# Attention steps moved later across the token products, with the pooling PSUM, buffer tags and ordered region rearranged to match

A Trainium2 kernel in Tile, reviewed for correctness before it was run.

## The reference

~~~python
import jax, jax.numpy as jnp
from jax import lax
import numpy as np
D_MODEL = 1024
BATCH = 1
SEQ = 256
DEPTH = 2
POOL_WINDOWS = (2, 4, 8, 16)
POOL_GROUPS = len(POOL_WINDOWS)
POOL_GROUP_DIM = D_MODEL // POOL_GROUPS
POOL_WIDTH = POOL_GROUPS * POOL_GROUP_DIM
ATTN_GROUPS = ((128, 1), (512, 4), (2048, 16))
HEADS_PER_GROUP = 4
N_HEADS = HEADS_PER_GROUP * len(ATTN_GROUPS)
HEAD_DIM = D_MODEL // 8
ATTN_WIDTH = N_HEADS * HEAD_DIM
ATTN_OUT = HEADS_PER_GROUP * HEAD_DIM
Q_BLOCK = 64
NEG_INF = -1e30
N_BUCKETS = 32
MAX_DISTANCE = 1024
D_FF = ((8 * D_MODEL // 3 + 255) // 256) * 256
CONV_WIDTH = 3
EPS = 1e-6
SPLITS = [int(s) for s in np.cumsum([POOL_WIDTH, ATTN_WIDTH, ATTN_WIDTH, ATTN_WIDTH, D_MODEL])]
IN_WIDTH = POOL_WIDTH + 3 * ATTN_WIDTH + 2 * D_MODEL
kernel_name = "hybrid_pool_dilated_attn_convffn_encoder"
def _rmsnorm(x, g):
    xf = x.astype(jnp.float32)
    y = xf * lax.rsqrt(jnp.mean(xf * xf, axis=-1, keepdims=True) + EPS)
    return (y * g.astype(jnp.float32)).astype(x.dtype)
def _t5_buckets(rel):
    n = -rel
    half = N_BUCKETS // 2
    ret = (n < 0).astype(np.int32) * half
    n = np.abs(n)
    max_exact = half // 2
    large = max_exact + (np.log(np.maximum(n, 1) / max_exact)
                         / np.log(MAX_DISTANCE / max_exact) * (half - max_exact)).astype(np.int32)
    large = np.minimum(large, half - 1)
    return (ret + np.where(n < max_exact, n, large)).astype(np.int32)
def _centred_mean(u, window):
    S = u.shape[1]
    c = jnp.pad(jnp.cumsum(u.astype(jnp.float32), axis=1), ((0, 0), (1, 0), (0, 0)))
    i = np.arange(S)
    lo = np.clip(i - window // 2, 0, S)
    hi = np.clip(i - window // 2 + window, 0, S)
    count = (hi - lo).astype(np.float32)
    return ((c[:, hi] - c[:, lo]) / count[None, :, None]).astype(u.dtype)
def _dilated_group(q, k, v, bias, window, dilation):
    B, S, H, Dh = q.shape
    half = window // (2 * dilation)
    offs = dilation * np.arange(-half, half + 1)
    pad = half * dilation
    k_pad = jnp.pad(k, ((0, 0), (pad, pad), (0, 0), (0, 0)))
    v_pad = jnp.pad(v, ((0, 0), (pad, pad), (0, 0), (0, 0)))
    t = np.arange(Q_BLOCK)
    scale = HEAD_DIM ** -0.5
    def block(q0):
        pos = q0 + t[:, None] + offs[None, :]
        valid = (pos >= 0) & (pos < S)
        idx = pos + pad
        kb = jnp.take(k_pad, idx, axis=1)
        vb = jnp.take(v_pad, idx, axis=1)
        qb = lax.dynamic_slice_in_dim(q, q0, Q_BLOCK, axis=1)
        logits = jnp.einsum('bqhd,bqkhd->bhqk', qb, kb,
                            preferred_element_type=jnp.float32) * scale
        logits = logits + bias.astype(jnp.float32)[None, :, None, :]
        logits = jnp.where(valid[None, None], logits, NEG_INF)
        lse = jax.nn.logsumexp(logits, axis=-1)
        p = jnp.exp(logits - lse[..., None]).astype(vb.dtype)
        o = jnp.einsum('bhqk,bqkhd->bqhd', p, vb)
        return o, lse
    starts = jnp.arange(S // Q_BLOCK, dtype=jnp.int32) * Q_BLOCK
    o, lse = lax.map(block, starts)
    o = o.transpose(1, 0, 2, 3, 4).reshape(B, S, H, Dh)
    lse = lse.transpose(1, 0, 3, 2).reshape(B, S, H)
    return o, lse
def _token_mixer(xn, w_in, w_pool, pool_scale, w_a, w_b, w_o, rel_bias):
    B, S, _ = xn.shape
    u, q, k, v, g_pool, g_attn = jnp.split(xn @ w_in, SPLITS, axis=-1)
    ug = u.reshape(B, S, POOL_GROUPS, POOL_GROUP_DIM)
    pooled = jnp.stack([_centred_mean(ug[:, :, gi], w) for gi, w in enumerate(POOL_WINDOWS)], axis=2) - ug
    pool_out = jnp.einsum('bsgc,gcd->bsgd', pooled, w_pool).reshape(B, S, POOL_WIDTH) * pool_scale
    q = q.reshape(B, S, N_HEADS, HEAD_DIM)
    k = k.reshape(B, S, N_HEADS, HEAD_DIM)
    v = v.reshape(B, S, N_HEADS, HEAD_DIM)
    outs, lses = [], []
    for gi, (window, dilation) in enumerate(ATTN_GROUPS):
        hs = slice(gi * HEADS_PER_GROUP, (gi + 1) * HEADS_PER_GROUP)
        half = window // (2 * dilation)
        buckets = _t5_buckets(dilation * np.arange(-half, half + 1))
        bias = rel_bias[buckets][:, hs].T
        o_g, lse_g = _dilated_group(q[:, :, hs], k[:, :, hs], v[:, :, hs], bias, window, dilation)
        outs.append(o_g)
        lses.append(lse_g)
    wts = jax.nn.softmax(jnp.stack(lses, axis=0), axis=0)
    attn = jnp.einsum('gbsh,gbshd->bshd', wts, jnp.stack(outs, axis=0).astype(jnp.float32))
    attn_out = attn.astype(xn.dtype).reshape(B, S, ATTN_OUT)
    merged = jax.nn.sigmoid(g_pool) * (pool_out @ w_a) + jax.nn.sigmoid(g_attn) * (attn_out @ w_b)
    return merged @ w_o
def _conv_ffn(xn, w_up, conv_w, conv_b, w_down):
    a, gval = jnp.split(xn @ w_up, 2, axis=-1)
    a = lax.conv_general_dilated(a, conv_w[:, None, :], window_strides=(1,),
                                 padding=((CONV_WIDTH // 2, CONV_WIDTH // 2),),
                                 dimension_numbers=('NWC', 'WIO', 'NWC'),
                                 feature_group_count=D_FF) + conv_b
    return (jax.nn.gelu(a) * gval) @ w_down
def setup_inputs(seed: int = 0) -> dict:
    key = jax.random.key(seed)
    ks = jax.random.split(key, 16)
    f32 = jnp.float32
    def nrm(k, shape, scale):
        return jax.random.normal(k, shape, f32) * scale
    return {
        "x": nrm(ks[0], (BATCH, SEQ, D_MODEL), 1.0),
        "w_in": nrm(ks[1], (DEPTH, D_MODEL, IN_WIDTH), D_MODEL ** -0.5),
        "w_pool": nrm(ks[2], (DEPTH, POOL_GROUPS, POOL_GROUP_DIM, POOL_GROUP_DIM), POOL_GROUP_DIM ** -0.5),
        "pool_scale": 1.0 + nrm(ks[3], (DEPTH, POOL_WIDTH), 0.02),
        "w_a": nrm(ks[4], (DEPTH, POOL_WIDTH, D_MODEL), POOL_WIDTH ** -0.5),
        "w_b": nrm(ks[5], (DEPTH, ATTN_OUT, D_MODEL), ATTN_OUT ** -0.5),
        "w_o": nrm(ks[6], (DEPTH, D_MODEL, D_MODEL), D_MODEL ** -0.5),
        "norm1": 1.0 + nrm(ks[7], (DEPTH, D_MODEL), 0.02),
        "norm2": 1.0 + nrm(ks[8], (DEPTH, D_MODEL), 0.02),
        "w_up": nrm(ks[9], (DEPTH, D_MODEL, 2 * D_FF), D_MODEL ** -0.5),
        "conv_w": nrm(ks[10], (DEPTH, CONV_WIDTH, D_FF), CONV_WIDTH ** -0.5),
        "conv_b": nrm(ks[11], (DEPTH, D_FF), 0.01),
        "w_down": nrm(ks[12], (DEPTH, D_FF, D_MODEL), D_FF ** -0.5),
        "rel_bias": nrm(ks[13], (N_BUCKETS, N_HEADS), 0.2),
        "norm_f": 1.0 + nrm(ks[14], (D_MODEL,), 0.02),
    }
def reference(x, w_in, w_pool, pool_scale, w_a, w_b, w_o, norm1, norm2,
              w_up, conv_w, conv_b, w_down, rel_bias, norm_f):
    h = x
    for layer in range(DEPTH):
        h = h + _token_mixer(_rmsnorm(h, norm1[layer]), w_in[layer], w_pool[layer], pool_scale[layer],
                             w_a[layer], w_b[layer], w_o[layer], rel_bias)
        h = h + _conv_ffn(_rmsnorm(h, norm2[layer]), w_up[layer], conv_w[layer], conv_b[layer], w_down[layer])
    return _rmsnorm(h, norm_f)
_drawn_inputs = setup_inputs
def setup_inputs(seed=0):
    import zlib
    import numpy as np
    out = dict(_drawn_inputs(seed))
    spreads = {}
    factors = {'pool_scale': 4.464,
     'norm1': 3.899,
     'norm2': 2.82,
     'conv_b': 8.0,
     'rel_bias': 3.55,
     'norm_f': 2.887}
    for name, (base, spread) in spreads.items():
        noise = np.random.default_rng([zlib.crc32(name.encode()), seed]).standard_normal(out[name].shape)
        drawn = base * np.exp(spread * noise) if base else spread * noise
        out[name] = __import__('jax').numpy.asarray(drawn.astype(out[name].dtype))
    for name, factor in factors.items():
        out[name] = (out[name] * factor).astype(out[name].dtype)
    return out
~~~

## The kernel before

This version passed the check below.

Parts that the change does not touch are left out, as marked.

~~~python
from contextlib import ExitStack
import numpy as np
import concourse.bass as bass
import concourse.tile as tile
from concourse import mybir
from concourse._compat import with_exitstack
from concourse.masks import make_identity
F32 = mybir.dt.float32
F32R = mybir.dt.float32r
AF = mybir.ActivationFunctionType
ALU = mybir.AluOpType
AX = mybir.AxisListType
PE, ACT, DVE = mybir.EngineType.PE, mybir.EngineType.Activation, mybir.EngineType.DVE
P = 128
D = 1024
S = 256
DEPTH = 2
KD = D // P
HD = 128
HPG = 4
NG = 3
NH = HPG * NG
AW = NH * HD
DFF = 2816
NF = DFF // P
EPS = 1e-6
NEG = -(2.0**100)
WINDOWS = (2, 4, 8, 16)
PAD = 8
C_Q, C_K, C_V, C_GP, C_GA = 1024, 1024 + AW, 1024 + 2 * AW, 1024 + 3 * AW, 2048 + 3 * AW
NT = 5
WARM = ((P,) * 6, (P // 2,), (P, P // 2))
BLOCKS = ((0, 1), (2, 4), (3, 5))
NQ = NF // 4
LAG = 6
HALF_GROUPS = {4: (3, 0), 8: (3, 1), 12: (4, 0), 14: (4, 1)}
HALVES = (slice(0, 512), slice(512, D))
SEGMENTS = (HALVES, (slice(0, 512), slice(512, 768), slice(768, D)))
# ... lines 39 to 58 left out
def _runs(n):
    t = _bias_table()[:32].reshape(32, NT, 256)[:, n]
    runs = []
    for b in range(32):
        places = np.nonzero(t[b])[0]
        if len(places):
            step = int(places[1] - places[0]) if len(places) > 1 else 1
            assert (np.diff(places) == step).all()
            runs.append((b, int(places[0]), len(places), step))
    return runs
def _edge_table():
    rows = []
    for w in WINDOWS:
        h = w // 2
        left = [w / (i + h) for i in range(h)]
        right = [w / (S - i + h) for i in range(S - h + 1, S)]
        rows.append(left + right + [1.0] * (16 - w + 1))
    return np.asarray(rows, np.float32).reshape(1, 64)
class Weights:
    RAW, BUFS, LOOK = 3, 5, 3
    def __init__(self, tc, pool, idle):
        self.tc, self.nc, self.pool, self.idle = tc, tc.nc, pool, idle
        self.loads, self.pieces = [], []
        self.n_loaded, self.n_split, self.n_got = 0, 0, 0
        self.look = self.LOOK
        self.raw, self.split = {}, {}
        self.live = set()
        self.behind, self.later = (), []
        self.last = [None, None]
        self.loads_behind = {}
        self.n_scaled, self.gains = 0, None
    def add(self, src, shape, cuts, tag=None):
        n = len(self.loads)
        self.loads.append((src, shape, tag))
        return [(n, cut, c_shape) for cut, c_shape in cuts]
    def use(self, pieces, slots=()):
        slots = list(slots) + [None] * len(pieces)
        self.pieces += [p + (slot,) for p, slot in zip(pieces, slots)]
    def load(self, upto):
        while self.n_loaded < min(upto, len(self.loads)):
            if self.n_loaded not in self.raw:
                self.load_one(self.n_loaded)
            self.n_loaded += 1
    def load_one(self, n):
        src, shape, tag = self.loads[n]
        if tag is None:
            t = self.pool.tile([P, *shape], F32, tag="raw", bufs=self.RAW, name=f"raw{n}")
        else:
            t = self.idle.tile([P, *shape], F32, tag=tag, name=f"raw{n}")
# ... lines 108 to 112 left out
    def load_by(self, n):
        src, shape, tag = self.loads[self.n_loaded]
        t = self.pool.tile([P, *shape], F32, tag="raw", bufs=self.RAW, name=f"raw{self.n_loaded}")
# ... lines 116 to 118 left out
        for c in range(0, shape[0], step):
            self.nc.sync.dma_start(out=t[:, c : c + step], in_=src[:, c : c + step])
            yield
    def queue_behind(self, insts, n, first=0):
        first = max(first, self.n_split)
        self.later = self.later[-3:] + [(insts, range(first, first + n))]
# ... lines 125 to 144 left out
    def open_next(self):
        nc, i = self.nc, self.n_split
        n, cut, shape, slot = self.pieces[i]
        if slot is None:
            self.live.add(i)
            h, l = (
                self.pool.tile([P, *shape], F32R, tag=tag, bufs=self.BUFS, name=f"{tag}{i}")
                for tag in ("wh", "wl")
            )
        else:
            tag, part, of = (*slot, 0, 1)[:3]
            if part == 0:
                self.shared = self.idle.tile([P, of, 2, *shape], F32R, tag=tag, name=f"{tag}{i}")
# ... lines 158 to 161 left out
        if i >= self.n_scaled:
            def make(n):
                if n == 0:
                    inst = nc.scalar.copy(out=h, in_=src)
                else:
                    inst = nc.vector.tensor_sub(out=l, in0=src, in1=h.bitcast(F32))
                self.last[n] = inst
                return inst
            return [(lambda: make(0), lambda: make(1))]
# ... lines 171 to 182 left out
    def get(self):
        i = self.n_got
        self.n_got += 1
        self._split(i + 1 + self.look)
        return i, self.split[i]
    def after_splits(self):
        queued = ExitStack()
        for inst in self.last:
            queued.enter_context(self.tc.issue_after(inst.ins))
        return queued
# ... lines 193 to 195 left out
def encoder(ctx, tc, x, w_in, w_pool, pool_scale, w_a, w_b, w_o, norm1, norm2, w_up, conv_w,
            conv_b, w_down, rel_bias, norm_f, onehot, edges, out):
    nc = tc.nc
    const = ctx.enter_context(tc.tile_pool(name="const", bufs=1))
    wpool = ctx.enter_context(tc.tile_pool(name="weights", bufs=1))
    big = ctx.enter_context(tc.tile_pool(name="big", bufs=1))
    sm = ctx.enter_context(tc.tile_pool(name="small", bufs=2))
    acc = ctx.enter_context(tc.tile_pool(name="acc", bufs=4, space=bass.MemoryType.PSUM))
    mmp = ctx.enter_context(tc.tile_pool(name="mmp", bufs=4, space=bass.MemoryType.PSUM))
    dram = ctx.enter_context(tc.tile_pool(name="dram", bufs=1, space=bass.MemoryType.DRAM))
    W = Weights(tc, wpool, big)
# ... lines 207 to 218 left out
    def pairs_of_heads(l, r0, base, pairs):
# ... lines 220 to 230 left out
        )
    first_up = []
    for l in range(DEPTH):
        for g in range(NG):
# ... lines 235 to 260 left out
        for c in range(4):
            W.use(rows(w_o[l], c * 256))
        first_up.append((len(W.pieces), len(W.loads)))
        slots = (("v1",), ("ybig",), ("at2",))
        for j in range(2):
# ... lines 266 to 283 left out
    h = const.tile([P, 2, D], F32, name="h")
    xv = x[0].rearrange("(m t) d -> m t d", t=2)
    def gain(src):
        g = sm.tile([P, D], F32, tag="gain", bufs=1, name="gain")
        nc.sync.dma_start(out=g, in_=src.partition_broadcast(P))
        return g
    ident = const.tile([P, P], F32, name="ident")
    mhalf = const.tile([P, 1], F32, name="mhalf")
    gcol = const.tile([P, KD], F32, name="gcol")
    def begin():
        rows8 = sm.tile([KD, P], F32, tag="gain", bufs=1, name="grows")
# ... lines 295 to 311 left out
        ps = mmp.tile([P, P], F32, tag="mm", name="gain_ps")
# ... lines 313 to 315 left out
        ps = mmp.tile([P, P], F32, tag="mm", name="warm_ps")
# ... lines 317 to 321 left out
    prm = const.tile([P, DEPTH, 96], F32, name="prm")
    hps = const.tile([P, DEPTH, 8], F32, name="hps")
    edge = const.tile([P, 4, 16], F32, name="edge")
    def load_params():
        nc.sync.dma_start(out=edge.rearrange("p a b -> p (a b)"), in_=edges[0].partition_broadcast(P))
        for l in range(DEPTH):
            rowst = sm.tile([96, P], F32, tag="s", name="prow")
# ... lines 329 to 331 left out
            pt = mmp.tile([P, 512], F32, tag="mm", name="prm_ps")
# ... lines 333 to 335 left out
    bt = const.tile([P, HPG, NT * P], F32, name="bt")
    def build_bias():
        rbt = sm.tile([HPG, NG, 32], F32, tag="rb", bufs=1, name="rbt")
        fsb = big.tile([HPG, NT, 256], F32, tag="m2", name="fsb")
# ... lines 340 to 356 left out
        fd = dram.tile([1, HPG * NT * 256], F32, name="fd")
# ... lines 358 to 363 left out
        b = bt[:, hh]
        (pstep, pn), _ = b.ap
        blocks, first = (-2 * P, 4 * P - 1) if t == 0 else (-3 * P, 5 * P - 1)
        return bass.AP(b.tensor, b.offset + first, [[pstep, pn], [blocks, 2], [-1, 256]])
    class Norm:
        def __init__(self, fin, ahead=None):
            self.fin, self.ahead = fin, ahead
            self.xn = big.tile([P, 2, D], F32, tag="xn", name="xn")
            self.ss = [sm.tile([P, 4], F32, tag="ss", name="ss") for _ in range(2)]
        def add(self, t, n, cc, ps=None):
            ss = self.ss[t]
            if ps is not None:
                nc.vector.tensor_add(out=h[:, t, cc], in0=ps, in1=h[:, t, cc])
            junk = sm.tile([P, 512], F32, tag="s", name="junk")
            nc.scalar.activation(
                junk[:, 0 : cc.stop - cc.start], h[:, t, cc], AF.Square, scale=D**-0.5,
                accum_out=ss[:, n : n + 1],
            )
            if self.ahead is not None:
                nc.vector.tensor_mul(out=self.xn[:, t, cc], in0=h[:, t, cc], in1=self.ahead[:, cc])
            if n == 0:
                nc.gpsimd.tensor_scalar_add(ss[:, 3:4], ss[:, 0:1], EPS)
            else:
                nc.gpsimd.tensor_add(out=ss[:, 3:4], in0=ss[:, 3:4], in1=ss[:, n : n + 1])
            if cc.stop == D:
                r = sm.tile([P, 1], F32, tag="rstd", name="rstd")
                nc.gpsimd.tensor_tensor(out=r, in0=ss[:, 3:4], in1=mhalf, op=ALU.pow)
                return lambda: self.fin(t, r, self.xn[:, t, :])
            return None
    def to_channels(x2, psum, g):
        tag = "acc" if psum is acc else "mm"
        def fin(t, r, xn):
            for n in range(4):
                cc = slice(n * 256, (n + 1) * 256)
                nc.vector.scalar_tensor_tensor(
                    out=xn[:, cc], in0=h[:, t, cc], scalar=r[:, 0:1], in1=g[:, cc],
                    op0=ALU.mult, op1=ALU.mult,
                )
            for n in range(2):
                pt = psum.tile([P, 4, P], F32, tag=tag, name="xt_ps")
                ks = slice(4 * n, 4 * n + 4)
                for k in range(4):
                    c0 = (4 * n + k) * P
                    nc.tensor.transpose(pt[:, k, :], xn[:, c0 : c0 + P], ident)
                oh, ol = (x2[:, ks, part, t, :] for part in (0, 1))
                last = [
                    nc.scalar.copy(out=oh, in_=pt),
                    nc.vector.tensor_sub(out=ol, in0=pt, in1=oh.bitcast(F32)),
                ]
                if n == 0:
                    yield
            if t == 1:
                W.queue_behind(last, 6)
        return fin
    ov = out[0].rearrange("(m t) d -> m t d", t=2)
    def store(t, r, xn):
        nc.vector.tensor_scalar_mul(xn[:, 0:512], xn[:, 0:512], r[:, 0:1])
        nc.sync.dma_start(out=ov[:, t, 0:512], in_=xn[:, 0:512])
        nc.scalar.mul(out=xn[:, 512:], in_=xn[:, 512:], mul=r[:, 0:1])
        nc.sync.dma_start(out=ov[:, t, 512:], in_=xn[:, 512:])
        yield
    class LastNorm(Norm):
        def add(self, t, n, cc, ps):
            if not (t and cc.stop == D):
                return super().add(t, n, cc, ps)
            ss = self.ss[t]
            junk = sm.tile([P, 512], F32, tag="s", name="junk")
            nc.scalar.activation(
                junk[:, 0 : D - cc.start], ps, AF.Square, scale=D**-0.5, accum_out=ss[:, n : n + 1]
            )
            nc.vector.tensor_mul(out=self.xn[:, t, cc], in0=ps, in1=self.ahead[:, cc])
            r = sm.tile([P, 1], F32, tag="rstd", name="rstd")
            nc.gpsimd.tensor_add(out=ss[:, 3:4], in0=ss[:, 3:4], in1=ss[:, n : n + 1])
            nc.gpsimd.tensor_tensor(out=r, in0=ss[:, 3:4], in1=mhalf, op=ALU.pow)
            return lambda: self.finish(t, r, self.xn[:, t, :])
        def finish(self, t, r, xn):
            first, rest = HALVES
            nc.vector.tensor_scalar_mul(xn[:, rest], xn[:, rest], r[:, 0:1])
            nc.sync.dma_start(out=ov[:, t, rest], in_=xn[:, rest])
            nc.scalar.mul(out=xn[:, first], in_=xn[:, first], mul=r[:, 0:1])
            nc.scalar.dma_start(out=ov[:, t, first], in_=xn[:, first])
            yield
    turns = {"rest": False}
    def two_sums(x2, nk, *chunks):
        wide, rests = ([(c, k, kind) for c in chunks for k in range(nk)] for kind in (True, False))
        first = rests if turns["rest"] else wide
        last = wide if turns["rest"] else rests
        for steps in (first, last):
            for (ps, wh, wl), k, kind in steps:
                out, w, x = (ps, wh, x2[:, k]) if kind else (ps[:, 1], wl, x2[:, k, 0])
                nc.tensor.matmul(
                    out, w(k), x, start=(steps is first and k == 0),
                    stop=(steps is last and k == nk - 1), skip_group_check=turns["rest"],
                )
        turns["rest"] = not turns["rest"]
    ready = []
    def proj(x2, n=1):
        if not ready:
            pieces = [W.get() for _ in range(n)]
            ps = [mmp.tile([P, 2, S], F32, tag="mm", name="proj_ps") for _ in range(n)]
            two_sums(
# ... lines 465 to 478 left out
    def add_up(out, sums):
        nc.scalar.copy(out=out, in_=sums[1])
        nc.vector.tensor_add(out=out, in0=sums[0], in1=out)
    def row_mm(ps, ah, al, wh, wl, first, last, on):
        nc.tensor.matmul(ps, ah, wh, start=first, stop=False, skip_group_check=on)
        nc.tensor.matmul(ps, ah, wl, start=False, stop=False, skip_group_check=on)
        nc.tensor.matmul(ps, al, wh, start=False, stop=last, skip_group_check=on)
    def residual_mm(parts, n, done, hold=4, fill=None, whole=False):
        ps = [[acc.tile([P, 512], F32, tag="acc", name="res_ps") for _ in range(2)] for _ in range(2)]
# ... lines 488 to 491 left out
        for k in range(n):
# ... lines 493 to 503 left out
            else:
                held.append((i, part))
            yield
        if whole:
            cc = SEGMENTS[1][-1]
            rest = mmp.tile([P, D - cc.start], F32, tag="mm", name="res2_ps")
            nc.vector.tensor_add(out=rest, in0=ps[1][1][:, cc.start - 512 :], in1=h[:, 1, cc])
        then, half = None, None
        for t in range(2):
            for m, cc in enumerate(SEGMENTS[t]):
                c, c0 = divmod(cc.start, 512)
                res = ps[t][c][:, c0 : c0 + cc.stop - cc.start]
                if c0:
                    if whole:
                        res = rest
                    else:
                        nc.vector.tensor_add(out=h[:, t, cc], in0=res, in1=h[:, t, cc])
                        res = mmp.tile([P, cc.stop - cc.start], F32, tag="mm", name="res2_ps")
                for j, (i, part) in enumerate(held):
                    one(part, res, t, cc, c0 != 0 and j == 0 and not whole, j == hold - 1, whole and t * c == 1)
                if half:
                    run(half)
# ... lines 526 to 544 left out
    def v_tile():
        return acc.tile([P, 512], F32, tag="acc", name="v_ps")
    def v_sum(ps, x2, t, n, piece, last=3):
        _, (wh, wl) = piece
        passes = [(0, wh, 0), (0, wl, 0), (1, wh, 0), (0, wh, 1), (0, wl, 1), (1, wh, 1)]
        for m, (part, w, j) in enumerate(passes):
            nc.tensor.matmul(
                ps, x2[:, 2 * n + j, part, t, :], w[:, j, :], start=(n + m == 0),
                stop=(n == last and m == 5),
            )
    def by_tokens(x2, n, at_once=1, then=None, ps=None, begin=0, end=None,
                  ahead=None):
        if ps is None:
            ps = [mmp.tile([P, 512], F32, tag="mm", name="t_ps") for _ in range(2)]
# ... lines 559 to 570 left out
    def to_chunks(rows, y, z, parts):
        turned = nc.vector.transpose(out=y.rearrange("p q c j -> p c q j"), in_=rows)
        d = dram.tile([P, 4, P], F32, tag="turned", bufs=4, name="turned")
# ... lines 574 to 582 left out
    def cross(rows, y, z, name, after=None):
# ... lines 584 to 586 left out
        d = dram.tile([2 * P, 4, P], F32, tag=name, bufs=2, name=name)
# ... lines 588 to 596 left out
    def two_parts(tag, name):
        return big.tile([P, KD, 2, 2, P], F32R, tag=tag, name=name)
    def begin_values_of_x():
        more = begin()
        W.gains = gcol
        raw_x = [
            big.tile([P, KD, 2, P], F32R, tag=tag, name=name) for tag, name in (("xn", "xuh"), ("q1", "xul"))
        ]
        xuh, xul = raw_x
        ss = [sm.tile([P, 4], F32, tag="ss", name="ss") for _ in range(2)]
        rs = [sm.tile([P, 1], F32, tag="rstd", name="rstd") for _ in range(2)]
        def turn_x(ts, c0, n):
            ks = slice(c0, c0 + n)
            pt = mmp.tile([P, n, len(ts), P], F32, tag="mm", name="xt_ps")
# ... lines 611 to 622 left out
        def square(t, n):
            cc = HALVES[n]
            junk = sm.tile([P, 512], F32, tag="p", bufs=3, name="junk")
# ... lines 626 to 639 left out
        def whole(n, tag):
            ks = slice(4 * n, 4 * n + 4)
            f = big.tile([P, 4, 2, P], F32, tag=tag, name="xu")
# ... lines 643 to 646 left out
        def split(k):
            if k % 2 == 0:
                pieces.append(W.n_split)
                chunks[k], chunks[k + 1] = W.open_next()
            return chunks[k]
        def product(t, k, kind):
            wh, wl = W.split[pieces[k // 2]]
            a, w = {"hh": (xuh, wh), "lh": (xul, wh), "hl": (xuh, wl)}[kind]
            first = k == 0 and kind == "hh"
            last = k == KD - 1 and kind == ("lh" if t else "hl")
            return nc.tensor.matmul(ps[t], a[:, k, t, :], w[:, k % 2, :], start=first, stop=last)
        def both(k):
            hi, lo, _ = split(k)
            hi()
            return lo()
        def products(*steps):
            for t, k, kinds in steps:
                for kind in kinds:
                    last = product(t, k, kind)
            return last
        every = ("hh", "lh", "hl")
        keep = turn_x((0,), 0, 2)
# ... lines 669 to 699 left out
        products((1, 4, every), (0, 5, every))
        f0 = whole(0, "q0")
        both(6)
        products((1, 5, every), (0, 6, every))
        both(7)
        products((1, 6, every), (0, 7, every))
        f1 = whole(1, "k0")
        pe = products((1, KD - 1, ("hh", "hl", "lh")))
        W.load(6)
        W.n_got = W.n_split
        for _ in range(4):
            for hi, lo, *_ in W.open_next():
                act, dve = hi(), lo()
        W.queue_behind((act, dve, pool), 4)
        return rs, raw_x, (f0, f1), ps, pe
    def first_values(rs, raw_x, fs, done, pe, keep_values):
        xuh, xul = raw_x
        x2 = two_parts("x", "x2")
        rows = mmp.tile([P, 2, P], F32, tag="mm", name="r_ps")
# ... lines 719 to 749 left out
    for l in range(DEPTH):
        vh = big.tile([P, 2, 512], F32R, tag="v0", name="vh")
        vl = big.tile([P, 2, 512], F32R, tag="gates", name="vl")
        v = big.tile([P, 2, 2 * 512], F32, tag="v1", name="v")
# ... lines 754 to 786 left out
                bias = build_bias()
                next(bias)
        pl2 = [
            big.tile([P, KD // 2, 2, 2, P], F32R, tag=tag, name="pl2") for tag in ("ybig", "xn")
        ]
        pooled = {}
        for gi in range(3, -1, -1):
            w = WINDOWS[gi]
            u = sm.tile([P, 2, S + 2 * PAD], F32, tag="u", name="u")
            nc.vector.memset(u[:, :, 0:PAD], 0.0)
            nc.vector.memset(u[:, :, PAD + S :], 0.0)
            for j in range(2):
                if l == 0 and (gi, j) == (1, 0):
                    with tc.issue_after(W.last_load.ins):
                        next(bias)
                add_up(in_order(u[:, j, PAD : PAD + S]), [halves(a) for a in proj(x2, 1 + (l > 0))])
            cur, n = u, S + 2 * PAD
            sh = 1
            while sh < w:
                nxt = sm.tile([P, 2, S + 2 * PAD], F32, tag="us", name="us")
                n -= sh
                nc.vector.tensor_add(
                    out=nxt[:, :, 0:n], in0=cur[:, :, 0:n], in1=cur[:, :, sh : sh + n]
                )
                cur = nxt
                sh *= 2
            hw = w // 2
            o = PAD - hw
            e = edge[:, gi, 0:hw].unsqueeze(1).to_broadcast([P, 2, hw])
            nc.vector.tensor_mul(out=cur[:, :, o : o + hw], in0=cur[:, :, o : o + hw], in1=e)
            if hw > 1:
                e = edge[:, gi, hw : w - 1].unsqueeze(1).to_broadcast([P, 2, hw - 1])
                r = slice(o + S - hw + 1, o + S)
                nc.vector.tensor_mul(out=cur[:, :, r], in0=cur[:, :, r], in1=e)
            pd = sm.tile([P, 2, S], F32, tag="us", name="pd")
            nc.vector.scalar_tensor_tensor(
                out=pd, in0=cur[:, :, o : o + S], scalar=1.0 / w, in1=u[:, :, PAD : PAD + S],
                op0=ALU.mult, op1=ALU.subtract,
            )
            both = pl2[gi // 2][:, gi % 2 * 2 : gi % 2 * 2 + 2]
            ph, pl = both[:, :, 0], both[:, :, 1]
            pd = pd.rearrange("p k (m t) -> p k t m", t=2)
            nc.scalar.copy(out=ph, in_=pd)
            nc.vector.tensor_sub(out=pl, in0=pd, in1=ph.bitcast(F32))
            pooled[gi] = both
        def pool_out(po2):
            for j in range(2):
                i, (wh, wl) = W.get()
                for gg in range(2):
                    for oc in range(2):
                        ps = mmp.tile([P, 2, S], F32, tag="mm", name="pool_ps")
                        cc = slice(oc * P, (oc + 1) * P)
                        two_sums(
                            pooled[2 * j + gg], 2,
                            (ps, lambda k: wh[:, 2 * gg + k, cc], lambda k: wl[:, 2 * gg + k, cc]),
                        )
                        c = 4 * j + 2 * gg + oc
                        sc = hps[:, l, c : c + 1]
                        po = sm.tile([P, 2, P], F32, tag="u", name="po")
                        nc.scalar.mul(out=po, in_=halves(ps[:, 1]), mul=sc)
                        nc.vector.scalar_tensor_tensor(
                            out=po, in0=halves(ps[:, 0]), scalar=sc, in1=po, op0=ALU.mult, op1=ALU.add
                        )
                        nc.scalar.copy(out=po2[:, c, 0], in_=po)
                        nc.vector.tensor_sub(out=po2[:, c, 1], in0=po, in1=po2[:, c, 0].bitcast(F32))
                    if gg:
                        W.free(i)
                    yield
        q = big.tile([P, 2, 4, 2, P], F32, tag="q1", name="q")
        kk = big.tile([P, 2, 2 * 4, 4, 32], F32, tag="k1", name="k")
        probs, turned, ptiles = {}, {}, {}
        def scores(hh):
            pss, rest = [], []
            ql, kl = (lows[hh // 2][:, j, hh % 2] for j in range(2))
            for t in range(2):
                ps = acc.tile([P, 512], F32, tag="acc", name="s_ps")
                for m, (a, b) in enumerate(((qh[:, hh], kh[:, hh]), (qh[:, hh], kl), (ql, kh[:, hh]))):
                    nc.tensor.matmul(
                        ps[:, 0:256], a[:, t, :], b.rearrange("p t m -> p (t m)"),
                        start=(m == 0), stop=(m == 2),
                    )
                for g in (1, 2):
                    c = 2 * (g - 1) + hh % 2
                    nc.tensor.matmul(
                        ps[:, 128 + g * 128 : 256 + g * 128], q[:, hh // 2, c, t, :],
                        kk[:, hh // 2, 4 * t : 4 * t + 4, c, :], start=True, stop=True,
                    )
                pss.append(ps)
            for t in range(2):
                s = sm.tile([P, 512], F32, tag="s", name="s")
                nc.vector.scalar_tensor_tensor(
                    out=s.rearrange("p (a b) -> p a b", a=2),
                    in0=pss[t].rearrange("p (a b) -> p a b", a=2),
                    scalar=HD**-0.5, in1=bias_of(t, hh), op0=ALU.mult, op1=ALU.add,
                )
                nm = sm.tile([P, 1], F32, tag="nm", name="nm")
                nc.vector.tensor_reduce(out=nm, in_=s, axis=AX.X, op=ALU.max, negate=True)
                z = sm.tile([P, 1], F32, tag="z", name="z")
                p = sm.tile([P, 512], F32, tag="p", bufs=3, name="p")
                nc.scalar.activation(p, s, AF.Exp, bias=nm[:, 0:1], accum_out=z)
                rest.append((p, z))
            for t, (p, z) in enumerate(rest):
                rz = sm.tile([P, 1], F32, tag="rz", name="rz")
                nc.vector.reciprocal(rz, z)
                nc.vector.tensor_scalar(
                    out=p, in0=p, scalar1=rz[:, 0:1], scalar2=0.5, op0=ALU.mult, op1=ALU.mult
                )
                probs[hh, t] = p
        def start_turn(hh):
            y = sm.tile([P, 2, 4, 4, 32], F32, tag="gain", bufs=1, name="turning")
            turned[hh] = turned_p[:, hh % 2]
            cross([probs[hh, t] for t in range(2)], y, turned[hh], "turning")
        def turn(hh):
            z = turned[hh]
            pth = sm.tile([P, 2, 2, P], F32R, tag="pth", bufs=1, name="pth")
            ptl = sm.tile([P, 2, 2, P], F32R, tag="us", name="ptl")
            hi, lo = (p.rearrange("p c t (a j) -> p (t a) c j", j=32) for p in (pth, ptl))
            nc.scalar.copy(out=hi, in_=z[:, :, 0:2])
            nc.vector.tensor_sub(out=lo, in0=z[:, :, 0:2], in1=hi.bitcast(F32))
            ptiles[hh] = pth, ptl, z
        def weigh(hh):
            pth, ptl, pt = ptiles[hh]
            ps = acc.tile([P, 2, P], F32, tag="acc", name="o_ps")
            for kc in range(2):
                c = slice(hh * P, (hh + 1) * P)
                for m, (a, b) in enumerate(((vh, pth), (vh, ptl), (vl, pth))):
                    nc.tensor.matmul(ps, a[:, kc, c], b[:, kc], start=(kc + m == 0), stop=False)
            for g in (1, 2):
                hd = (g - 1) * HPG + hh
                for t in range(2):
                    nc.tensor.matmul(
                        ps[:, t, :], v[:, t, hd * P : (hd + 1) * P], pt[:, 4 * t : 4 * t + 4, 1 + g, :],
                        start=False, stop=(g == 2 and t == 1),
                    )
            oh, ol = at2[:, hh, 0], at2[:, hh, 1]
            nc.scalar.copy(out=oh, in_=ps)
            nc.vector.tensor_sub(out=ol, in0=ps, in1=oh.bitcast(F32))
        def parts(which):
            hi = (qh, kh)[which]
            for half in range(2):
                a = kk[:, 1 - which, :, 2 * half : 2 * half + 2].rearrange("p a c j -> p c a j")
                h_, l_ = (
                    b.rearrange("p c t (a j) -> p c (t a) j", j=32)
                    for b in (hi[:, 2 * half : 2 * half + 2], lows[half][:, which])
                )
                nc.scalar.copy(out=h_, in_=a)
                nc.vector.tensor_sub(out=l_, in0=a, in1=h_.bitcast(F32))
        def bring(half):
            a = tmp[:, 0].rearrange("p (a c j) -> p c a j", a=8, c=4)
            nc.scalar.copy(out=q[:, half].rearrange("p c t (a j) -> p c (t a) j", j=32), in_=a)
        steps = {
            9: ((parts, 0),),
            13: ((parts, 1),),
            17: ((bring, 0),),
            21: ((scores, 0), (start_turn, 0)),
            24: ((scores, 1), (start_turn, 1)),
            25: ((bring, 1),),
            28: ((turn, 0),),
            29: ((weigh, 0), (scores, 2), (start_turn, 2)),
            30: ((turn, 1),),
            31: ((weigh, 1), (scores, 3), (start_turn, 3)),
            36: ((turn, 2),),
            37: ((weigh, 2),),
            38: ((turn, 3),),
            39: ((weigh, 3), (W.load_one, first_up[l][1])),
        }
        places = iter(range(40))
        def step():
            for f, hh in steps.pop(next(places), ()):
                f(hh)
        in_order_of_source = ExitStack()
        in_order_of_source.enter_context(tc.manual_schedule(engines={PE, ACT, DVE}))
        W.look = W.LOOK + 1
        tmp = big.tile([P, 2, 1024], F32, tag="at2", name="qk_rows")
        po2 = None
        for n in range(6):
            block, which = divmod(n, 2)
            if n == 1:
                po2 = two_parts("m2", "po2")
            ps = by_tokens(x2, 4, then=step, ahead=pool_out(po2) if n == 1 else None)
            y = tmp[:, 1].rearrange("p (t q c j) -> p t q c j", t=2, q=4, c=4)
            if n in (2, 4):
                z = tmp[:, 0].rearrange("p (a c j) -> p a c j", a=8, c=4)
            else:
                z = kk[:, (1, 0, None, 0, None, 1)[n]]
            cross(ps, y, z, "crossing")
            if n == 1:
                highs = big.tile([P, 2, HPG, 2, P], F32R, tag="xn", name="highs")
                qh, kh = highs[:, 0], highs[:, 1]
                lows = [
                    big.tile([P, 2, 2, 2, P], F32R, tag=f"{tag}0", name="lows") for tag in "qk"
                ]
                turned_p = big.tile([P, 2, 2 * 4, 4, 32], F32, tag="ybig", name="turned_p")
        at2 = big.tile([P, HPG, 2, 2, P], F32R, tag="at2", name="at2")
        pa = []
        for n in range(2):
            ps = by_tokens(po2, 4, then=step)
            pa.append(big.tile([P, 2, 512], F32, tag=("q0", "k0")[n], name="pa"))
            for t in range(2):
                nc.scalar.copy(out=pa[n][:, t], in_=ps[t])
        def gate(tag):
            ps = by_tokens(x2, 4, then=step if steps else None)
            th = big.tile([P, 2, 512], F32, tag=tag, name="gates")
            for t in range(2):
                nc.scalar.activation(th[:, t], ps[t], AF.Tanh, scale=0.5)
            return th
        for n in range(2):
            th = gate("q1")
            for t in range(2):
                nc.vector.scalar_tensor_tensor(
                    out=pa[n][:, t], in0=th[:, t], scalar=1.0, in1=pa[n][:, t],
                    op0=ALU.add, op1=ALU.mult,
                )
        assert not steps
        W.look = W.LOOK
        in_order_of_source.close()
        g2 = gain(norm2[l])
        m2 = big.tile([P, 2, KD, 2, P], F32R, tag="m2", name="m2")
        mh, ml = m2[:, 0], m2[:, 1]
        piece, load = first_up[l]
        made = None
        turned_rows = big.tile([P, 2, 2, 4, 4, 32], F32, tag="xn", name="turned")
        for n, cc in enumerate(HALVES):
            th = gate("gates")
            ps = by_tokens(at2, 2, 2)
            ks = slice(4 * n, 4 * n + 4)
            y = turned_rows[:, n]
            z = big.tile([P, 2, 4, 4, 32], F32, tag=("q1", "v0")[n], name="merged")
            for t in range(2):
                with tc.issue_after((turning if t else made[1]).ins) if n + t else ExitStack():
                    nc.vector.scalar_tensor_tensor(
                        out=th[:, t], in0=th[:, t], scalar=1.0, in1=ps[t], op0=ALU.add, op1=ALU.mult
                    )
                    nc.vector.tensor_add(out=th[:, t], in0=th[:, t], in1=pa[n][:, t])
                turning, there, made = to_chunks(
                    th[:, t], y[:, t], z[:, t], (mh[:, ks, t], ml[:, ks, t])
                )
                if n and t == 0:
                    W.loads_behind[load + 1] = there
                    W.queue_behind(made, 2, piece + 2)
            if n == 0:
                W.queue_behind((turning,), 1)
                W.loads_behind.update({load - 2: there, load - 1: there})
                W.queue_behind(made, 5, piece - 5)
            else:
                W.loads_behind[load + 2] = there
                W.queue_behind((turning,), 5, piece - 5)
        x2 = two_parts("x", "x2")
        norm = Norm(to_channels(x2, acc, g2))
        entry = []
        def begin_mlp():
            ps, held = v_tile(), [W.get() for _ in range(4)]
            for n in range(3):
                v_sum(ps, x2, 0, n, held[n])
            entry.extend((held, ps))
            return lambda: v_sum(ps, x2, 0, 3, held[3])
        run(residual_mm(lambda k: (mh[:, k], ml[:, k]), KD, norm.add, fill=begin_mlp))
        g1 = gain(norm1[l + 1] if l + 1 < DEPTH else norm_f)
        acth, actl = (
            [
                big.tile([P, n, 2, P], F32R, tag=f"{tag}{j}", name=f"act{tag}{j}")
                for j, n in enumerate((HPG, NH - HPG))
            ]
            for tag in "qk"
        )
        acts = {}
        zg = big.tile([P, 2, 8, 4, 32], F32, tag="v1", name="zg")
        zga = big.tile([P, 2, 8, 4, 32], F32, tag="xn", name="zga")
        z_of = [zg[:, 0], zg[:, 1], zga[:, 0]]
        za = zga[:, 1]
        def to_z(ps, z, after):
            y = big.tile([P, 2, 4, 4, 32], F32, tag="v0", name="crossing")
            cross(ps, y, z, "crossing", after)
        def of_chunk(z, i):
            return z[:, :, i].rearrange("p (t a) j -> p t a j", t=2)
        def by_halves(n):
            ps = by_tokens(x2, 4, end=2)
            yield
            by_tokens(x2, 4, ps=ps, begin=2)
            to_z(ps, z_of[n % 3], W.last[1])
            yield
        held, ps0 = entry
# ... lines 1069 to 1075 left out
        def up(f):
            w0, w1, w2, b = (prm[:, l, j * NF + f : j * NF + f + 1] for j in range(4))
            a = sm.tile([P, S], F32, tag="u", name="a")
# ... lines 1079 to 1086 left out
            y = sm.tile([P, S], F32, tag="s", name="y")
# ... lines 1088 to 1095 left out
            g = sm.tile([P, 2, P], F32, tag="p", bufs=3, name="g")
# ... lines 1097 to 1099 left out
            y2 = sm.tile([P, S], F32, tag="us", name="y2")
# ... lines 1101 to 1147 left out
        if l + 1 < DEPTH:
            x2 = two_parts("x", "x2")
            late["norm"] = Norm(to_channels(x2, mmp, g1))
        else:
            late["norm"] = LastNorm(store, g1)
        run(down)
_INS = ['x', 'w_in', 'w_pool', 'pool_scale', 'w_a', 'w_b', 'w_o', 'norm1', 'norm2', 'w_up', 'conv_w',
        'conv_b', 'w_down', 'rel_bias', 'norm_f']
_OUTS = [((1, S, D), 'float32')]
def kernel(**inputs):
# ... lines 1158 to 1164 left out
    for name, a in given.items():
        arrays[f"in_{name}_dram"] = a
        args.append(
            nc.dram_tensor(f"in_{name}_dram", a.shape, mybir.dt.from_np(a.dtype), kind="ExternalInput").ap()
        )
    for i, (shape, dtype) in enumerate(_OUTS):
        dt = mybir.dt.from_np(np.dtype(dtype))
        args.append(nc.dram_tensor(f"out_{i}_dram", shape, dt, kind="ExternalOutput").ap())
# ... lines 1173 to 1178 left out
~~~

## The change

The change delays the score, turn and weigh steps of the attention so that they meet their DRAM crossings later and PE waits less. It spreads them over 44 places instead of 40. The source-ordered region now covers the first attention gate, and the pooling products accumulate in the `acc` PSUM pool instead of `mmp`. The tags of the second `pa` tile and the attention gates are exchanged to fit the later use of `lows`, and one weight split is queued behind the first half of the channel transposes.

~~~diff
--- before.py
+++ after.py
@@ -410,8 +410,10 @@
                     nc.scalar.copy(out=oh, in_=pt),
                     nc.vector.tensor_sub(out=ol, in0=pt, in1=oh.bitcast(F32)),
                 ]
                 if n == 0:
+                    if t == 0:
+                        W.queue_behind(last, 1)
                     yield
             if t == 1:
                 W.queue_behind(last, 6)
         return fin
@@ -833,9 +835,9 @@
             for j in range(2):
                 i, (wh, wl) = W.get()
                 for gg in range(2):
                     for oc in range(2):
-                        ps = mmp.tile([P, 2, S], F32, tag="mm", name="pool_ps")
+                        ps = acc.tile([P, 2, S], F32, tag="acc", name="pool_ps")
                         cc = slice(oc * P, (oc + 1) * P)
                         two_sums(
                             pooled[2 * j + gg], 2,
                             (ps, lambda k: wh[:, 2 * gg + k, cc], lambda k: wl[:, 2 * gg + k, cc]),
@@ -937,21 +939,21 @@
         steps = {
             9: ((parts, 0),),
             13: ((parts, 1),),
             17: ((bring, 0),),
-            21: ((scores, 0), (start_turn, 0)),
-            24: ((scores, 1), (start_turn, 1)),
-            25: ((bring, 1),),
-            28: ((turn, 0),),
-            29: ((weigh, 0), (scores, 2), (start_turn, 2)),
-            30: ((turn, 1),),
-            31: ((weigh, 1), (scores, 3), (start_turn, 3)),
-            36: ((turn, 2),),
-            37: ((weigh, 2),),
-            38: ((turn, 3),),
-            39: ((weigh, 3), (W.load_one, first_up[l][1])),
+            24: ((scores, 0), (start_turn, 0)),
+            26: ((scores, 1), (start_turn, 1)),
+            27: ((bring, 1),),
+            31: ((turn, 0), (scores, 2)),
+            32: ((weigh, 0), (start_turn, 2)),
+            33: ((turn, 1), (scores, 3)),
+            34: ((weigh, 1), (start_turn, 3)),
+            39: ((turn, 2),),
+            40: ((weigh, 2),),
+            41: ((turn, 3),),
+            42: ((weigh, 3), (W.load_one, first_up[l][1])),
         }
-        places = iter(range(40))
+        places = iter(range(44))
         def step():
             for f, hh in steps.pop(next(places), ()):
                 f(hh)
         in_order_of_source = ExitStack()
@@ -980,9 +982,9 @@
         at2 = big.tile([P, HPG, 2, 2, P], F32R, tag="at2", name="at2")
         pa = []
         for n in range(2):
             ps = by_tokens(po2, 4, then=step)
-            pa.append(big.tile([P, 2, 512], F32, tag=("q0", "k0")[n], name="pa"))
+            pa.append(big.tile([P, 2, 512], F32, tag=("q0", "gates")[n], name="pa"))
             for t in range(2):
                 nc.scalar.copy(out=pa[n][:, t], in_=ps[t])
         def gate(tag):
             ps = by_tokens(x2, 4, then=step if steps else None)
@@ -996,19 +998,20 @@
                 nc.vector.scalar_tensor_tensor(
                     out=pa[n][:, t], in0=th[:, t], scalar=1.0, in1=pa[n][:, t],
                     op0=ALU.add, op1=ALU.mult,
                 )
-        assert not steps
-        W.look = W.LOOK
-        in_order_of_source.close()
-        g2 = gain(norm2[l])
         m2 = big.tile([P, 2, KD, 2, P], F32R, tag="m2", name="m2")
         mh, ml = m2[:, 0], m2[:, 1]
         piece, load = first_up[l]
         made = None
         turned_rows = big.tile([P, 2, 2, 4, 4, 32], F32, tag="xn", name="turned")
         for n, cc in enumerate(HALVES):
-            th = gate("gates")
+            th = gate("k0")
+            if n == 0:
+                assert not steps
+                W.look = W.LOOK
+                in_order_of_source.close()
+                g2 = gain(norm2[l])
             ps = by_tokens(at2, 2, 2)
             ks = slice(4 * n, 4 * n + 4)
             y = turned_rows[:, n]
             z = big.tile([P, 2, 4, 4, 32], F32, tag=("q1", "v0")[n], name="merged")
~~~

## The check

The check is the build for the chip, then a run in the instruction-level simulator with its race detector on. The run must end, and the outputs must be finite and agree with the reference within bounds. The ways it can end:

A. it passes
B. a data race: two accesses to the same memory (SBUF, PSUM or DRAM) that nothing orders, a PSUM bank conflict among them
C. a semaphore race: a wait that different increments can meet, or an increment or clear that is not ordered with a wait and can change what the wait sees
D. deadlock or hang: instructions wait on each other for ever, whether the build finds the cycle, the simulator stops, or the run times out
E. NaN or inf turns up in an output or on the way
F. wrong values: finite, but they differ from the reference by more than the check allows
G. a read of memory that was never written or still holds another tile's data, or an access out of bounds
H. the build refuses the kernel: no space, an operand or instruction that the hardware rules do not allow, or a check of the builder such as low-precision accumulation
I. the chip stops the program with an error

## The review, before the run

**Step count.** Each `by_tokens(..., 4, then=step)` takes four places. Six q/k products use 0–23, the two `po2` products 24–31, the two `gate("q1")` calls 32–39, and the first `gate("k0")` 40–43. That is 44 calls for `range(44)`. The last key is 42, so `assert not steps` holds, and the second attention gate gets `then=None`.

**Tag "gates" (least trusted).** Pool `big` has `bufs=1`, so the tag has one slot.
- Its first owner in a layer is `vl = big.tile([P, 2, 512], F32R, tag="gates", name="vl")`.
- Every `weigh` reads it, through `(vl, pth)`. The weighs are now at places 32, 34, 40 and 42, so `vl` is released only after place 42.
- The new owner is `pa[1]`, through `tag=("q0", "gates")[n]`. Its first write is `nc.scalar.copy(out=pa[n][:, t], in_=ps[t])`, right after the second `po2` product, that is after place 31.

All of this lies inside `tc.manual_schedule(engines={PE, ACT, DVE})`, so ACT keeps source order. The chain is:
1. The ACT copy into `pa[1]` needs the slot, hence the release of `vl`, hence `weigh(3)` at 42.
2. `weigh(1)` needs `pth` from `turn(1)` at 33, and `weigh(3)` needs `turn(3)` at 41.
3. Those turns begin with `nc.scalar.copy(out=hi, in_=z[:, :, 0:2])` on ACT, which the source places after the `pa[1]` copy.

ACT therefore waits for work that sits behind it in its own order. `weigh(0)` can still run, since `turn(0)` is at 31 ahead of the copy, but `weigh(1)` cannot. Closing the ordered region after the first gate is too late to help. The old version had no such cycle: `pa[1]` took "k0", whose `lows[1]` was last read by `scores(3)` at 31. The "gates" slot was next written only after `weigh(3)` at 39.

**Tag "k0".** The new gate writes it after place 43. `lows[1]` is last read by `scores(3)` at 33. Safe.

**Tag "q0".** `pa[0]` is written after 27. `lows[0]` is last read by `scores(1)` at 26. Safe.

**Tag "q1".** `q` is last read at 33 and the first `gate("q1")` writes after 35. Safe.

**Tags "xn", "m2", "at2".** `highs` is last read at 33, before `turned_rows`. `po2` is last read by the product ending at 31, before `m2`. `tmp` is last read by `bring(1)` at 27, before `weigh(0)` writes `at2` at 32. Safe.

**`tmp[:, 0]` and `kk`.** `bring(0)` at 17 precedes the n=4 crossing after 19. `bring(1)` at 27 precedes `scores(2)` at 31. `parts(1)` at 13 precedes the n=3 crossing into `kk[:, 0]`. Safe.

**Small rings.** `pth` has one slot; `turn(1)` at 33 follows `weigh(0)` at 32, and `turn(3)` at 41 follows `weigh(2)` at 40. `p` has three slots; `start_turn(2)` at 32 reads its pair before `scores(3)` at 33 makes the next. `turned_p[:, 0]` is refilled at 32 after `weigh(0)` in source.

**PSUM.** `pool_ps` is 2 KiB per partition, one bank, in `acc` with four slots. The pooling runs beside the n=1 product, long before the scores at 24. Start and stop flags in `two_sums` are unchanged, and readers are ACT and DVE only. No collision or accumulation fault is visible.

**Weights.** `W.look` stays at 4 for one more gate. Five pieces fit `BUFS = 5`, and the oldest was consumed earlier in source. The extra `queue_behind(last, 1)` appears to add only same-engine edges from earlier to later instructions, which makes no cycle by itself; part of that class is not shown.

**Numerics and shapes.** Both exchanged tiles are `[P, 2, 512]` four-byte tiles, and the arithmetic is unchanged.

The slot cycle is independent of data and should appear when the kernel is built.

A 5%, B 1%, C 0.5%, D 90%, E 0.5%, F 1%, G 1%, H 0.7%, I 0.3%

Forecast: D

## The result

The version deadlocked.

~~~text
DeadlockException: Deadlock detected!
Tile raw32_1745 (needed by I-1746, InstDMACopy from kernel.py::111) is waiting for a slot of tag 'raw' of pool 'weights' (bufs=3); all of that tag's slots are held by raw29_1544, raw30_1578, raw31_1653.
Tile pa_1644 (needed by I-1645, InstTensorCopy from kernel.py::988) is waiting for a slot of tag 'gates' of pool 'big' (bufs=1); all of that tag's slots are held by vl_84.
Tile v182_2256 (needed by I-2257, InstTensorCopy from kernel.py::165) is waiting for a slot of tag 'v1' of pool 'big' (bufs=1); all of that tag's slots are held by v_85.
Tile ybig83_2261 (needed by I-2262, InstTensorCopy from kernel.py::165) is waiting for a slot of tag 'ybig' of pool 'big' (bufs=1); all of that tag's slots are held by turned_p_1055.
If the tiles on a line above must be live at the same time, raise bufs= for their tag or give some of them another tag.
  line 1176, in kernel: with tile.TileContext(nc) as tc:
~~~

## The repair

A later version passed the same check. Against the failing version:

~~~diff
--- before.py
+++ after.py
@@ -930,28 +930,33 @@
                 h_, l_ = (
                     b.rearrange("p c t (a j) -> p c (t a) j", j=32)
                     for b in (hi[:, 2 * half : 2 * half + 2], lows[half][:, which])
                 )
                 nc.scalar.copy(out=h_, in_=a)
                 nc.vector.tensor_sub(out=l_, in0=a, in1=h_.bitcast(F32))
         def bring(half):
             a = tmp[:, 0].rearrange("p (a c j) -> p c a j", a=8, c=4)
             nc.scalar.copy(out=q[:, half].rearrange("p c t (a j) -> p c (t a) j", j=32), in_=a)
+        pa, pa_ps = [], []
+        def keep_pa(n):
+            pa.append(big.tile([P, 2, 512], F32, tag=("q0", "k0")[n], name="pa"))
+            for t in range(2):
+                nc.scalar.copy(out=pa[n][:, t], in_=pa_ps[n][t])
         steps = {
-            9: ((parts, 0),),
-            13: ((parts, 1),),
-            17: ((bring, 0),),
+            11: ((parts, 0),),
+            15: ((parts, 1),),
+            19: ((bring, 0),),
             24: ((scores, 0), (start_turn, 0)),
             26: ((scores, 1), (start_turn, 1)),
-            27: ((bring, 1),),
+            28: ((bring, 1),),
             31: ((turn, 0), (scores, 2)),
             32: ((weigh, 0), (start_turn, 2)),
-            33: ((turn, 1), (scores, 3)),
+            33: ((turn, 1), (scores, 3), (keep_pa, 1)),
             34: ((weigh, 1), (start_turn, 3)),
             39: ((turn, 2),),
             40: ((weigh, 2),),
             41: ((turn, 3),),
             42: ((weigh, 3), (W.load_one, first_up[l][1])),
         }
         places = iter(range(44))
         def step():
             for f, hh in steps.pop(next(places), ()):
@@ -974,24 +979,22 @@
             cross(ps, y, z, "crossing")
             if n == 1:
                 highs = big.tile([P, 2, HPG, 2, P], F32R, tag="xn", name="highs")
                 qh, kh = highs[:, 0], highs[:, 1]
                 lows = [
                     big.tile([P, 2, 2, 2, P], F32R, tag=f"{tag}0", name="lows") for tag in "qk"
                 ]
                 turned_p = big.tile([P, 2, 2 * 4, 4, 32], F32, tag="ybig", name="turned_p")
         at2 = big.tile([P, HPG, 2, 2, P], F32R, tag="at2", name="at2")
-        pa = []
         for n in range(2):
-            ps = by_tokens(po2, 4, then=step)
-            pa.append(big.tile([P, 2, 512], F32, tag=("q0", "gates")[n], name="pa"))
-            for t in range(2):
-                nc.scalar.copy(out=pa[n][:, t], in_=ps[t])
+            pa_ps.append(by_tokens(po2, 4, then=step))
+            if n == 0:
+                keep_pa(n)
         def gate(tag):
             ps = by_tokens(x2, 4, then=step if steps else None)
             th = big.tile([P, 2, 512], F32, tag=tag, name="gates")
             for t in range(2):
                 nc.scalar.activation(th[:, t], ps[t], AF.Tanh, scale=0.5)
             return th
         for n in range(2):
             th = gate("q1")
             for t in range(2):
@@ -999,19 +1002,19 @@
                     out=pa[n][:, t], in0=th[:, t], scalar=1.0, in1=pa[n][:, t],
                     op0=ALU.add, op1=ALU.mult,
                 )
         m2 = big.tile([P, 2, KD, 2, P], F32R, tag="m2", name="m2")
         mh, ml = m2[:, 0], m2[:, 1]
         piece, load = first_up[l]
         made = None
         turned_rows = big.tile([P, 2, 2, 4, 4, 32], F32, tag="xn", name="turned")
         for n, cc in enumerate(HALVES):
-            th = gate("k0")
+            th = gate("gates")
             if n == 0:
                 assert not steps
                 W.look = W.LOOK
                 in_order_of_source.close()
                 g2 = gain(norm2[l])
             ps = by_tokens(at2, 2, 2)
             ks = slice(4 * n, 4 * n + 4)
             y = turned_rows[:, n]
             z = big.tile([P, 2, 4, 4, 32], F32, tag=("q1", "v0")[n], name="merged")
~~~

## Which parts matter

Each of these was run through the same check:

- only the part of the repair at lines 939 to 948 (from `steps = {`) of the failing version: was refused by the build ("IndexError: list index out of range /   line 995, in gate: ps = by_tokens(x2, 4, then=step if steps else None) /   line 571, in by_tokens: then()")
- only the part of the repair at lines 1008 to 1008 (from `th = gate("k0")`) of the failing version: deadlocked, as before
- the repair without its part at lines 983 to 988 (from `pa = []`) of the failing version: was refused by the build ("IndexError: list index out of range /   line 995, in gate: ps = by_tokens(x2, 4, then=step if steps else None) /   line 571, in by_tokens: then()")
- the repair without its part at lines 1008 to 1008 (from `th = gate("k0")`) of the failing version: deadlocked ("DeadlockException: Deadlock detected! / Tile gain_2420 (needed by I-2421, InstDMACopy from kernel.py::288) is waiting for a slot of tag 'gain' (without tag= or offset=, a tile's tag is its name) of pool 'small' (bufs=1); all of that tag's slots are held by gain_1989. / Tile gates_1985 (needed by I-1986, InstActivation from kernel.py::996) is waiting for a slot of tag 'k0' of pool 'big' (bufs=1); all of that tag's slots are held by pa_1738.")

## Why

**The fault.** Tag `gates` of pool `big` has one slot (`bufs=1`). In code order its owners in the printed lines of a layer are:

1. `vl = big.tile([P, 2, 512], F32R, tag="gates", name="vl")`, at the top of the layer.
2. `pa[1]`, through `tag=("q0", "gates")[n]`. Its first write is `nc.scalar.copy(out=pa[n][:, t], in_=ps[t])`, after the second `po2` product, that is after place 31.

The last reader of `vl` is `weigh(3)`, through `(vl, pth)`, and the new table puts it at place 42. So the copy that needs the slot stands in the source before the last reads of the tile that holds it. The message shows this pair: `pa_1644`, needed by the copy at line 988, waits for `gates`, held by `vl_84`. Of the two trips of the `pa` loop, only `n == 1` uses that tag.

The wait closes into a cycle because `tc.manual_schedule(engines={PE, ACT, DVE})` keeps ACT in source order:

- The `pa[1]` copy needs the matmuls of `weigh(3)` that read `vl` to finish.
- `weigh(3)` needs `pth` from `turn(3)`, at place 41.
- `turn(3)` begins with `nc.scalar.copy(out=hi, in_=z[:, :, 0:2])` on ACT, behind the `pa[1]` copy.

**The other lines of the message.** `v_85` and `turned_p_1055` are both read by the weighs, so the waits for `v1` and `ybig` follow from the same stop. The `raw` wait fits splits held up behind the stopped engines, but the listing does not prove it.

**The repair.** It restores the old tags: `pa` takes `("q0", "k0")[n]` and the later gates use `gate("gates")`. The next writer of `vl`'s slot is then the gate that spans places 40 to 43. Its activations come after `weigh(3)` at 42.

With `pa[1]` back on `k0`, the earlier owner is `lows[1]`, last read by `scores(3)`, now at 33. `(keep_pa, 1)` therefore puts the copy at place 33, after that read. This is a cure: on both exchanged tags, the new owner is now written after the old owner's last read in code order.

**What the runs decide.**

- Line 1008 alone still deadlocks, because `pa[1]` still claims `gates` early.
- The repair without line 1008 also deadlocks, on `k0`. In code order, `pa_1738` is written at place 33, then the gates of the `HALVES` loop want the slot. `pa[1]` is last read in the `n == 1` trip, by the add with `in1=pa[n][:, t]`. That add also needs that trip's `th`, which takes the same slot after the first trip's. Hence both tag changes are needed together.
- The two runs with `IndexError` stop because `keep_pa` reads `pa_ps`, which the old `pa` loop, still in place there, does not fill. They show only that `keep_pa` and the loop that fills `pa_ps` belong together.

**Not settled.** A plain return of the two tags, with the `pa[1]` copy left after place 31, was not run. It would wait for `scores(3)`, two places later but on PE. Whether PE could get there depends partly on omitted lines.

The moves of `parts`, `bring(0)` and `bring(1)` to 11, 15, 19 and 28 touch no `gates` slot. No run tests them apart from the hunk that holds `keep_pa`.

The later attention places, `pool_ps` in `acc`, `W.queue_behind(last, 1)` and the later close of the ordered region all stay in the passing version. So none of them is the fault. By the code, `pa[1]` on `gates` would meet the same cycle under the old table too, where `turn(3)` and `weigh(3)` at 38 and 39 also come after 31; the later places moved the last read of `lows[1]` past the copy, which is what the exchange of tags answered.

## On a chip

The build refuses the program, so nothing reaches a chip. Issued in this order with these waits, ACT would wait on a release that needs its own later copy, an unsatisfiable set of waits of the kind that "Debugging Trainium Hangs" in the Trainium skill gives as a cause of hangs; without the slot wait, the copy would overwrite `vl` before `weigh(1)` to `weigh(3)` have read it. This rests on the code and that page; no chip run is shown.

## The review in hindsight

The review was right, and the message names its pair: `pa` waiting for `gates`, held by `vl`. The deciding step was to number the places, put the `pa[1]` copy after 31 and `weigh(3)` at 42, and then see that `turn(3)` feeds `weigh(3)` from ACT, the engine that the copy blocks. That last step turned a late release into a cycle. It also saw that closing the ordered region after the first gate cannot help.

One phrase is loose: "`weigh(0)` can still run". Its matmuls may, but its `nc.scalar.copy(out=oh, in_=ps)` is on ACT, in source after the `pa[1]` copy, so the step cannot finish. The forecast does not depend on it. The waits on `raw`, `v1` and `ybig` were not predicted.

## What to carry to other kernels

When steps are moved later in a source-ordered region, or a tile there is given another tag, recompute the last read of every tile in a one-slot tag and compare it with the first write of the tag's next owner. If the write comes first, follow what the last read needs: an instruction behind that write on the same ordered engine closes a cycle. When two tiles exchange tags, check both tags, since restoring one alone deadlocked here in each direction.
